# A change to a kernel

A Trainium2 kernel in raw Bass. Each change is traced through the code before it is run; then its result is given, and at the end why.

## The inputs

From the reference program:

~~~python
D_MODEL = 1024
BATCH = 1
SEQ = 1024
DEPTH = 2
DEC_BATCH = 8
DEC_SEQ = 8
PAST_LEN = 1024
PAGE_SIZE = 128
HEAD_DIM = 64
N_HEADS_A = 8
N_HEADS_B = 4
DIL_PAIRS = ((128, 1), (512, 4), (2048, 16))
WIN_MAX = 2048
Q_BLOCK = 128
ROPE_THETA = 500000.0
ROPE_DIM = HEAD_DIM // 4
A_W = N_HEADS_A * HEAD_DIM
B_W = N_HEADS_B * 2 * HEAD_DIM
D_IN = 3 * A_W + 3 * B_W
D_MIX = A_W + B_W
SPLITS = [A_W, 2 * A_W, 3 * A_W, 3 * A_W + B_W, 3 * A_W + 2 * B_W]
POOL_WINDOWS = (2, 4, 8, 16)
POOL_MAX = 16
POOL_STATE = POOL_MAX - 1
POOL_GROUP = D_MODEL // len(POOL_WINDOWS)
D_FF = -(-8 * D_MODEL // (3 * 256)) * 256
N_AB_LAYERS = (DEPTH + 1) // 2
N_POOL_LAYERS = DEPTH // 2
RMS_EPS = 1e-6
SUBLN_EPS = 1e-5
NEG = -1e30
kernel_name = 'hybrid_dilated_diff_pool_decoder_step'
_drawn_inputs = setup_inputs
def setup_inputs(seed: int = 0) -> dict:
    key = jax.random.key(seed)
    ks = jax.random.split(key, 24)
    f32 = jnp.float32
    n_pages = PAST_LEN // PAGE_SIZE
    n_phys = (5 * DEC_BATCH * n_pages + 3) // 4
    win = min(WIN_MAX, PAST_LEN)
    def nrm(k, shape, scale=1.0):
        return jax.random.normal(k, shape, f32) * scale
    perm = jax.random.permutation(ks[7], n_phys)[: DEC_BATCH * n_pages]
    page_table = perm.reshape(DEC_BATCH, n_pages).astype(jnp.int32)
    return {
        'x_prompt': nrm(ks[0], (BATCH, SEQ, D_MODEL)),
        'x_sample': nrm(ks[1], (DEC_BATCH, DEC_SEQ, D_MODEL)),
        'cache_k_b': nrm(ks[2], (N_AB_LAYERS, n_phys, PAGE_SIZE, N_HEADS_B, 2 * HEAD_DIM)),
        'cache_v_b': nrm(ks[3], (N_AB_LAYERS, n_phys, PAGE_SIZE, N_HEADS_B, 2 * HEAD_DIM)),
        'cache_win_k_a': nrm(ks[4], (N_AB_LAYERS, DEC_BATCH, win, N_HEADS_A, HEAD_DIM)),
        'cache_win_v_a': nrm(ks[5], (N_AB_LAYERS, DEC_BATCH, win, N_HEADS_A, HEAD_DIM)),
        'state_pool': nrm(ks[6], (N_POOL_LAYERS, DEC_BATCH, POOL_STATE, D_MODEL)),
        'page_table': page_table,
        'ln_mix': 1.0 + nrm(ks[8], (DEPTH, D_MODEL), 0.05),
        'ln_ffn': 1.0 + nrm(ks[9], (DEPTH, D_MODEL), 0.05),
        'ln_final': 1.0 + nrm(ks[10], (D_MODEL,), 0.05),
        'w_in': nrm(ks[11], (N_AB_LAYERS, D_MODEL, D_IN), D_MODEL ** -0.5),
        'w_out': nrm(ks[12], (N_AB_LAYERS, D_MIX, D_MODEL), D_MIX ** -0.5),
        'lambda_q1': nrm(ks[13], (N_AB_LAYERS, HEAD_DIM), 0.1),
        'lambda_k1': nrm(ks[14], (N_AB_LAYERS, HEAD_DIM), 0.1),
        'lambda_q2': nrm(ks[15], (N_AB_LAYERS, HEAD_DIM), 0.1),
        'lambda_k2': nrm(ks[16], (N_AB_LAYERS, HEAD_DIM), 0.1),
        'subln_g': 1.0 + nrm(ks[17], (N_AB_LAYERS, 2 * HEAD_DIM), 0.05),
        'pool_w': nrm(ks[18], (N_POOL_LAYERS, len(POOL_WINDOWS), POOL_GROUP, POOL_GROUP), POOL_GROUP ** -0.5),
        'pool_scale': 0.5 + nrm(ks[19], (N_POOL_LAYERS, D_MODEL), 0.05),
        'w_gate': nrm(ks[20], (DEPTH, D_MODEL, D_FF), D_MODEL ** -0.5),
        'w_up': nrm(ks[21], (DEPTH, D_MODEL, D_FF), D_MODEL ** -0.5),
        'w_down': nrm(ks[22], (DEPTH, D_FF, D_MODEL), D_FF ** -0.5),
    }
def setup_inputs(seed=0):
    import zlib
    import numpy as np
    out = dict(_drawn_inputs(seed))
    spreads = {}
    factors = {}
    for name, (base, spread) in spreads.items():
        noise = np.random.default_rng([zlib.crc32(name.encode()), seed]).standard_normal(out[name].shape)
        drawn = base * np.exp(spread * noise) if base else spread * noise
        out[name] = jnp.asarray(drawn.astype(out[name].dtype))
    for name, factor in factors.items():
        out[name] = (out[name] * factor).astype(out[name].dtype)
    return out
~~~

## The kernel

This version passes the check below. Parts that the changes do not touch are left out, as marked.

~~~python
from contextlib import ExitStack
import numpy as np
import concourse.bass as bass
from concourse import mybir
F32 = mybir.dt.float32
F32R = mybir.dt.float32r
I32 = mybir.dt.int32
ALU = mybir.AluOpType
ACT = mybir.ActivationFunctionType
AX = mybir.AxisListType
P = 128
D = 1024
KD = D // P
S = 1024
DB, T = 8, 8
NS = DB * T
NT = S + NS
# ... lines 18 to 20 left out
CH = ((0, 384), (384, 384), (768, 320))
NC = len(CH)
# ... lines 23 to 70 left out
    main, head, before, state, rows = [], [], [], [], []
# ... lines 72 to 81 left out
def build_step(nc, d):
    st = ExitStack()
    with st:
# ... lines 85 to 91 left out
        ident = persistent("ident", [P, P])
        ones = persistent("ones", [P, P])
        gains = persistent("gains", [P, 49])
        small = persistent("small", [P, 24])
        xn_at = at[0]
        xn = persistent("xn", [P, KD, 2, NT], F32R)
        rest = at[0]
        def placed(name, off, shape, dt=F32):
            return nc.alloc_sbuf_tensor_at(name, shape, dt, offset=off)
        ws = [placed("ws0", rest, [P, 2, 2048], F32R), placed("ws1", rest + 32768, [P, 2, 2048], F32R),
              placed("ws2", rest + 49152, [P, 2, 2048], F32R)]
        wraw = placed("wraw", rest + 16384, [P, 2, 2048])
# ... lines 104 to 110 left out
        wo3 = placed("wo3", rest + 65536, [P, 2, 2048], F32R)
# ... lines 112 to 124 left out
        osam = placed("osam", rest + 103552, [P, 2, 4, NS])
# ... lines 126 to 134 left out
        knT = placed("knT", q + 44032, [P, 2, 4, NS])
        dmask = placed("dmask", q + 46080, [P, 2, PAST + NS])
# ... lines 137 to 140 left out
        ptab = placed("ptab", rest + 105600, [1, DB * NPAGE], I32)
        qkv = placed("qkv", rest, [P, 2, 3, 8, 128])
        pmask = placed("pmask", rest + 24576, [P, 2, S])
        sm = placed("sm", rest + 32768, [P, 4, 2, S])
        pT = placed("pT", rest + 65536, [P, 2, 2, 8, P])
# ... lines 146 to 153 stand in the diff
        psq = placed("psq", rest + 49152, [P, 2, CW])
        prstd = placed("prstd", rest + 52224, [P, NT])
        pxf = placed("pxf", rest + 56576, [P, 4, CW])
        mix_gain = placed("mix_gain", xn_at, [P, KD, 2, NT])
# ... lines 158 to 163 left out
        ps = st.enter_context(nc.psum_tensor("ps", [P, 8, 512], F32))
        qs_dram = nc.dram_tensor("q_rows", [2, S, 512], F32, kind="Internal").ap()
        def sem(name):
            return st.enter_context(nc.semaphore(name))
# ... lines 168 to 200 left out
        unit_loaded = [sem(f"unit_loaded{i}") for i in range(2)]
        unit_hi = sem("unit_hi")
        unit_lo = sem("unit_lo")
# ... lines 204 to 208 left out
        group_done = sem("group_done")
# ... lines 210 to 233 left out
        dec_stored = sem("dec_stored")
# ... lines 235 to 240 left out
        scores_done = sem("scores_done")
        scores_masked = sem("scores_masked")
# ... lines 243 to 247 left out
        probs_turned = sem("probs_turned")
        probs_out_act = sem("probs_out_act")
        probs_out_dve = sem("probs_out_dve")
        values_done = sem("values_done")
        outputs_hi = sem("outputs_hi")
        outputs_lo = sem("outputs_lo")
        head_squares_ready = sem("head_squares_ready")
# ... lines 255 to 261 stand in the diff
        bands_loaded = sem("bands_loaded")
        rows_turned = sem("rows_turned")
        rows_squared = sem("rows_squared")
# ... lines 265 to 285 left out
        def unit_src(kind, layer, b):
            if kind == "out":
                return d["w_out"][0].rearrange("(k p) n -> p k n", p=P)[:, :, b * 256:(b + 1) * 256]
            if kind == "gate":
                return d["w_gate"][layer].rearrange("(k p) n -> p k n", p=P)[:, :, bass.ts(b, 256)]
            if kind == "up":
                return d["w_up"][layer].rearrange("(k p) n -> p k n", p=P)[:, :, bass.ts(b, 256)]
            if kind == "down":
                return d["w_down"][layer].rearrange("(b j p) n -> b p j n", p=P, j=2)[b]
            return d["pool_w"][0].rearrange("g (k p) n -> p (g k) n", p=P)
# ... lines 296 to 307 left out
        NORM_BUF = {1: (csq, crstd, cxf), 3: (psq, prstd, pxf)}
# ... lines 309 to 312 left out
        def gate_up_part(n, first):
            return (n % 2, n // 2) if first else divmod(n, NC)
# ... lines 315 to 320 left out
            return mix_gain[:, :, 0, 768:896]
        ROPE0 = {0: 0, 1: 9, 3: 18, 4: 27}
        def T2(par, n):
# ... lines 324 to 337 stand in the diff
            return pair, pair // 4, i, P * (i + 1)
        def head_rows(s):
            return slice(64 * s, 64 * s + 64)
        def turn_groups(u):
            pair, mix, i, n = unit_at(u)
            return [(s, k0, min(4, i + 1 - k0)) for k0 in range(0, i + 1, 4) for s in range(1 if mix else 2)]
        def next_round(step):
            pair, i = divmod(step, 8)
            return (pair + 1, i - 3) if pair < 7 and 3 <= i < 7 else None
        group_number, group_emptied, act_groups, dve_groups = {}, [], {}, {}
# ... lines 348 to 378 left out
        def prompt_dve(dve):
            tt, ts, stt = dve.tensor_tensor, dve.tensor_scalar, dve.scalar_tensor_tensor
            def masked(u):
                pair, mix, i, n = unit_at(u)
# ... lines 383 to 401 left out
            def combine(u):
                pair, mix, i, n = unit_at(u)
# ... lines 404 to 408 left out
            def gather(u):
                pair, mix, i, n = unit_at(u)
                if mix:
                    return
                if u >= 2:
                    dve.wait_ge(values_done, u - 1)
                for s, k0, cnt in turn_groups(u):
                    if s == 0:
                        t = group_number[(u, s, k0)]
                        dve.wait_ge(probs_turned, t + 1)
                        dve.tensor_copy(pT[:, u % 2, s, k0:k0 + cnt], turned_blocks(t, cnt)).then_inc(probs_out_dve, 1)
            def k_copy(pair, r):
                t = group_number[("qk", pair, r)]
                half = r % 2
                dve.wait_ge(probs_turned, t + 1)
                dve.tensor_copy(qk[:, pair % 2, 1, 512 * half:512 * half + 512], ps[:, 4 + t % 2]).then_inc(qk_ready[1], 1)
            def low(pair, g):
                if pair < 4:
                    dve.wait_ge(outputs_hi, 2 * pair + g + 1)
                    o = xn[:, pair, :, g * 512:(g + 1) * 512]
                    tt(o[:, 1], ps[:, 6 + g], o[:, 0].bitcast(F32), ALU.subtract).then_inc(outputs_lo, 1)
# ... lines 430 to 432 left out
            for step in range(UNITS + OUT_LAG):
                if 0 <= step - TURN_LAG < UNITS:
                    gather(step - TURN_LAG)
                if 0 <= step - 1 < UNITS:
                    weights(step - 1)
                if step < UNITS:
                    masked(step)
                if 0 <= step - 1 < UNITS:
                    combine(step - 1)
                if step < UNITS and next_round(step) and next_round(step)[1] >= 2:
                    k_copy(*next_round(step))
# ... lines 444 to 449 stand in the diff
                for s in range(2):
                    st_ = pstat[:, u % 4, s]
                    act.wait_ge(scores_masked, 2 * u + s + 1)
                    act.activation(sm[:, u % 4, s, 0:n], sm[:, u % 4, s, 0:n], ACT.Exp, bias=st_[:, 0:1],
                                   scale=-1.0, accum_out=st_[:, 2:3]).then_inc(exps_ready, 1)
            def gather(u):
                mix = unit_at(u)[1]
                if u >= 2:
                    act.wait_ge(values_done, u - 1)
                for s, k0, cnt in turn_groups(u):
                    if s or mix:
                        t = group_number[(u, s, k0)]
                        act.wait_ge(probs_turned, t + 1)
                        act.activation(pT[:, u % 2, s, k0:k0 + cnt], turned_blocks(t, cnt), ACT.Copy).then_inc(probs_out_act, 1)
            def q_copy(pair, r):
                t = group_number[("qk", pair, r)]
                act.wait_ge(probs_turned, t + 1)
                act.activation(qk[:, pair % 2, 0, 512 * r:512 * r + 512], ps[:, 4 + t % 2], ACT.Copy, scale=-0.125).then_inc(qk_ready[0], 1)
# ... lines 468 to 487 stand in the diff
                if t >= 2:
                    pe.wait_ge(*group_emptied[t - 2])
            def turn_qk(pair, r):
                part, half = divmod(r, 2)
                t = group_number[("qk", pair, r)]
# ... lines 493 to 495 left out
                for i in range(4):
                    q_ = pe.transpose(ps[:, 4 + t % 2, i * P:(i + 1) * P], qkv[:, pair % 2, part, 4 * half + i], ident[:])
                q_.then_inc(probs_turned, 1)
            def score_pieces(u):
                return [(c0, s) for c0 in range(0, unit_at(u)[3], 512) for s in range(2)]
            def scores(u, pieces):
                pair, mix, i, n = unit_at(u)
# ... lines 503 to 510 left out
                for c0, s in pieces:
                    w = min(512, n - c0)
                    rows = head_rows(s)
                    q_ = mm(ps[:, score_bank(i, s) + c0 // 512, 0:w], qk[rows, pair % 2, 0, i * P:(i + 1) * P],
# ... lines 515 to 517 left out
            def turn_p(u, groups):
                pair, mix, i, n = unit_at(u)
                if mix:
                    pe.wait_ge(probs_combined, u - 31)
                for s, k0, cnt in groups:
# ... lines 523 to 526 left out
                    for k in range(k0, k0 + cnt):
                        q_ = pe.transpose(ps[:, 4 + t % 2, (k - k0) * P:(k - k0 + 1) * P], sm[:, u % 4, s, k * P:(k + 1) * P], ident[:])
                    q_.then_inc(probs_turned, 1)
            def values(u):
                pair, mix, i, n = unit_at(u)
# ... lines 532 to 534 left out
                if i % 4 == 0 and pair:
                    pe.wait_ge(outputs_hi, 2 * (pair - 1) + g + 1)
                    if pair <= 4:
                        pe.wait_ge(outputs_lo, 2 * (pair - 1) + g + 1)
# ... lines 539 to 541 left out
                for kt in range(i + 1):
                    for s in range(1 if mix else 2):
                        rows = slice(0, P) if mix else head_rows(s)
                        q_ = mm(ps[rows, 6 + g, (i % 4) * P:(i % 4 + 1) * P], qkv[:, pair % 2, 2, kt, rows], pT[:, u % 2, s, kt],
                                start=(kt == 0), stop=(kt == i))
                q_.then_inc(values_done, 1)
            for r in range(4):
                turn_qk(0, r)
# ... lines 550 to 555 stand in the diff
                    first = 1 if unit_at(u)[1] else 2
                    turn_p(u, groups[:first])
                    scores(step, pieces[2:])
                    if groups[first:]:
                        turn_p(u, groups[first:])
                else:
# ... lines 562 to 569 stand in the diff
        TWOS = (PAIRS - 1) // 2
        @block.sync
        def _(sp):
            sp.dma_start(ident[:], const("ident")).then_inc(consts_loaded, 16)
            for i in range(9):
                n = P if i < 8 else NS
                if i >= 3:
                    sp.wait_ge(input_transposed, i - 2)
                src = d["x_prompt"][0, i * P:(i + 1) * P] if i < 8 else d["x_sample"].rearrange("b t n -> (b t) n")
                sp.dma_start(xin[0:n, i % 3], src).then_inc(input_rows_loaded[i % 3], 16)
                if i == 1:
                    for name, r0, rows in (("ln_mix", 0, 16), ("ln_ffn", 16, 16), ("ln_final", 32, 8), ("pool_scale", 40, 8),
                                           ("subln_g", 48, 1)):
                        src = d[name] if name == "ln_final" else d[name].rearrange("l n -> (l n)")
                        sp.dma_start(grow[r0:r0 + rows], src.rearrange("(k p) -> k p", p=P)).then_inc(consts_loaded, 16)
# ... lines 585 to 638 left out
            sp.wait_ge(dec_values_done, 2 * DB - 3)
            load_window(DB - 1, vraw, "cache_win_v_a", dec_v_loaded)
            sp.wait_ge(dec_values_done, 2 * DB - 2)
            load_pages(pages, vraw, "cache_v_b", dec_v_loaded)
            sp.wait_ge(sample_rows_stored, 16 * (2 + 2 * DB))
            sp.wait_ge(dec_values_done, 2 * DB - 1)
            sp.wait_ge(dec_k_turned, 8 * (2 * DB - 1))
            for slot in rows_stored:
                sp.wait_ge(slot, 16 * 6 * NTILE // 3)
            for pair in range(8):
                mix, j = divmod(pair, 4)
                kn, vn = ("o_kb_p", "o_vb_p") if mix else ("o_wk_p", "o_wv_p")
                srcs = (qs_dram[mix].rearrange("(i p) n -> p i n", p=P),
                        d[kn][0, 0].rearrange("(i p) h n -> p i (h n)", p=P),
                        d[vn][0, 0].rearrange("(i p) h n -> p i (h n)", p=P))
                if pair >= 2:
                    sp.wait_ge(probs_turned, group_number[("qk", pair - 2, 3)] + 1)
                for a in range(2):
                    sp.dma_start(qkv[:, pair % 2, a], srcs[a][:, :, j * P:(j + 1) * P]).then_inc(qk_loaded[pair % 2], 16)
                if pair == 0:
                    for m, name in enumerate(("maskA", "maskB")):
                        sp.dma_start(pmask[:, m], const(name)).then_inc(mask_loaded, 16)
# ... lines 661 to 673 stand in the diff
                    for kind in kinds:
                        load(kind, layer, b, unit_of(layer, kind, b), raw_slot(layer, kind, b, par))
                block_loads(layer, 0, ("gate", "up"))
# ... lines 677 to 682 left out
                if layer == 0:
                    load("pool", 0, 0, 37, 1)
# ... lines 685 to 688 left out
                    sp.wait_ge(group_done, POOL_A)
# ... lines 690 to 692 left out
            for i in range(9):
                n = P if i < 8 else NS
                sp.wait_ge(out_rows_ready, i + 1)
                dst = d["o_y_p"][0, i * P:(i + 1) * P] if i < 8 else d["o_y_s"].rearrange("b t n -> (b t) n")
# ... lines 697 to 700 left out
        def _(pool):
            for g in range(6):
                rot = ROPE0.get(g)
                for i in range(8):
# ... lines 705 to 709 left out
                    dst = (qs_dram[g // 3, i * P:(i + 1) * P] if g % 3 == 0 else
# ... lines 711 to 717 left out
                if g in (4, 5):
                    dst = d["o_kb_s" if g == 4 else "o_vb_s"][0].rearrange("b t h n -> (b t) (h n)")
                    pool.dma_start(dst, toks[:, g]).then_inc(sample_rows_stored, 16)
                if g in (1, 2):
                    dst = d["o_wk_s" if g == 1 else "o_wv_s"][0].rearrange("b t h n -> b t (h n)")
                    for b in range(DB):
                        pool.dma_start(dst[b, PAST - T:PAST], toks[b * T:(b + 1) * T, g]).then_inc(sample_rows_stored, 16)
            pool.wait_ge(sample_rows_stored, 16 * (2 + 2 * DB))
            def move_window(b):
                for src, dst in (("cache_win_k_a", "o_wk_s"), ("cache_win_v_a", "o_wv_s")):
                    a, o = (d[n][0, bass.ds(b, 1)].rearrange("a t h n -> (a t) (h n)") for n in (src, dst))
                    pool.dma_start(o[0:PAST - T], a[T:PAST]).then_inc(windows_moved, 16)
            for u in range(UNITS):
                pair, mix, i, n = unit_at(u)
                if i == 3:
                    pool.wait_ge(mask_loaded, 32)
                    move_window(pair)
                for s in range(1 if mix else 2):
# ... lines 736 to 741 stand in the diff
            for i in range(9):
                rows = Y(i).rearrange("p (k n) -> p k n", n=P)
                n = P if i < 8 else NS
                pool.wait_ge(rows_scaled, i + 1)
                pool.tensor_tensor(rows, rows, pool_gain()[0:n], ALU.mult).then_inc(rows_ready, 1)
            pool.wait_ge(rows_ready, 9)
            pool.dma_start(d["o_pl_p"][0, 0], Y(7)[P - STATE:P]).then_inc(state_stored, 16)
            for b in range(DB):
# ... lines 750 to 752 left out
        def _(act):
            for i in range(9):
                n = P if i < 8 else NS
                act.wait_ge(input_transposed, i + 1)
                act.activation(x[:, :, i * P:i * P + n], T2(i % 2, n), ACT.Copy).then_inc(x_ready, 1)
            act.wait_ge(lambda_dots, 2)
            act.activation(small[0:1, 2:4], small[0:1, 0:2], ACT.Exp).then_inc(lambda_exps, 1)
            def square(r, k):
                for c, (c0, cn) in enumerate(CH if k == KD - 1 else ((0, NT),)):
# ... lines 762 to 764 left out
                    dst = sq[:, k % 2, c0:c0 + cn] if k else rstd[:]
# ... lines 766 to 810 left out
            def to_osam(b, m):
                act.wait_ge(dec_combined, b * 2 + (m + 1))
                act.activation(osam[:, m, :, bass.ds(b * T, T)], ps[:, 3, 256:288].rearrange("p (j t) -> p j t", t=T),
                               ACT.Copy).then_inc(dec_stored, 1)
# ... lines 815 to 830 left out
            with act.Fori(1, DB - 1) as b:
                dec_act(b, 0)
                dec_act(b, 1)
            dec_act(DB - 1, 0)
            dec_act(DB - 1, 1, True)
# ... lines 836 to 865 stand in the diff
                        act.wait_ge(group_done, b * ADD_PER + FFN_A[layer])
                    elif isinstance(b, int) and b == 0:
                        if layer:
                            act.wait_ge(band_done, 24 if kind == "up" else 16)
                            if kind == "up":
                                act.wait_ge(state_stored, 160)
                        else:
                            act.wait_ge(group_done, 20 if kind == "up" else 18)
                    else:
                        act.wait_ge(gate_up_done, b * GU_PER + FFN_G[layer])
                    hi(unit_of(layer, kind, b), raw_slot(layer, kind, b, par), ws[KINDS.index(kind)])
            def hidden(layer, b, par):
                g0 = b * GU_PER + FFN_G[layer]
                first = isinstance(b, int) and b == 0
                act.wait_ge(group_done, FFN_A[layer] if first else b * ADD_PER + (FFN_A[layer] - ADD_PER))
                for n in range(GU_PER + 1):
# ... lines 882 to 887 left out
                    if n >= 1:
# ... lines 889 to 891 left out
                        act.activation(hh[:, par, j, 0, c0:c0 + cn], act_h[:, (n - 1) % 2, 0:cn], ACT.Copy).then_inc(hidden_hi, 1)
# ... lines 893 to 898 left out
            def ffn(layer):
# ... lines 900 to 905 left out
                hidden(layer, 0, 0)
                ffn_hi(layer, 1, ("gate", "up"))
                with act.Fori(0, TWOS - 1) as i:
# ... lines 909 to 916 stand in the diff
                act.activation(NORM_BUF[r][1][:, c0:c0 + cn], ps[:, chunk_sum_bank(c), 0:cn], ACT.Sqrt, bias=small[:, 8:9],
                               scale=1.0 / D).then_inc(roots_ready, 1)
            def chunk_hi(r, f):
                c, k = divmod(f, KD)
                c0, cn = CH[c]
                act.wait_ge(norm_pieces, HL0[r] + f + 1)
                act.activation(xn[:, k, 0, c0:c0 + cn], NORM_BUF[r][2][:, f % 4, 0:cn], ACT.Copy).then_inc(norm_hi, 1)
            def chunk_square(r, c, k):
                c0, cn = CH[c]
                sq_, sums, _ = NORM_BUF[r]
                act.wait_ge(group_added, ADD0[r] + KD * c + k + 1)
                fold = 7 * c + k - 1
                if k and fold >= 2:
# ... lines 930 to 936 stand in the diff
                if c and k == 2:
                    chunk_root(1, c - 1)
                if c and 3 <= k < 7:
                    chunk_hi(1, KD * (c - 1) + 2 * (k - 3))
                    chunk_hi(1, KD * (c - 1) + 2 * (k - 3) + 1)
                if idx == 20:
                    ffn_hi(0, 0, ("gate",))
                if idx == 22:
# ... lines 945 to 949 left out
            act.wait_ge(group_done, LAST_0)
            hi(37, 1, wpool)
            def row_square(i):
                n = P if i < 8 else NS
                act.wait_ge(rows_turned, i + 1)
                act.activation(Y(i), R2(i % 2, n), ACT.Square, accum_out=ytstat[0:n, i, 0:1]).then_inc(rows_squared, 1)
                act.wait_ge(rows_squared, i + 1)
                act.activation(ytstat[0:n, i, 1:2], ytstat[0:n, i, 0:1], ACT.Sqrt, bias=small[0:n, 8:9],
                               scale=1.0 / D).then_inc(rows_rooted, 1)
# ... lines 959 to 1009 left out
        def _(dve):
# ... lines 1011 to 1108 left out
            def dec_dve(b, m, final):
# ... lines 1110 to 1116 left out
                ts(dstat[:, m, 1:2], dstat[:, m, 0:1], -0.125, None, ALU.mult).then_inc(dec_negmax, 1)
# ... lines 1118 to 1122 left out
                dve.reciprocal(dstat[:, m, 3:4], dstat[:, m, 2:3]).then_inc(dec_recip, 1)
                dve.wait_ge(dec_recip, dd + 1)
                mix_w = (dmix[:, 1, 0:32], comb[:, 2]) if m else (dmix[:, 0], comb[:, 0:2].rearrange("p a n -> p (a n)"))
                ts(*mix_w, dstat[:, m, 3:4], None, ALU.mult).then_inc(dec_weights, 1)
# ... lines 1127 to 1132 left out
            with dve.Fori(0, DB - 1) as b:
                dec_dve(b, 0, False)
                dec_dve(b, 1, False)
            dec_dve(DB - 1, 0, True)
            dec_dve(DB - 1, 1, True)
# ... lines 1138 to 1146 stand in the diff
                fold = 7 * c + k - 1
                dve.wait_ge(squares_ready, SQ0[r] + KD * c + k + 1)
                if k > 1:
                    dve.wait_ge(squares_added, FD0[r] + fold)
                tt(sums[:, c0:c0 + cn], sums[:, c0:c0 + cn], sq_[:, fold % 2, 0:cn], ALU.add).then_inc(squares_added, 1)
            def chunk_recip(r, c):
                c0, cn = CH[c]
                sums = NORM_BUF[r][1]
                dve.wait_ge(roots_ready, RT0[r] + c + 1)
                dve.reciprocal(sums[:, c0:c0 + cn], sums[:, c0:c0 + cn]).then_inc(rstd_ready, 1)
            def chunk_piece(r, f):
                c, k = divmod(f, KD)
                c0, cn = CH[c]
                _, sums, pieces = NORM_BUF[r]
# ... lines 1161 to 1164 left out
                stt(pieces[:, f % 4, 0:cn], x[:, k, c0:c0 + cn], gains[:, GAIN[r] + k:GAIN[r] + k + 1], sums[:, c0:c0 + cn],
                    ALU.mult, ALU.mult).then_inc(norm_pieces, 1)
            def chunk_low(r, f):
                c, k = divmod(f, KD)
                c0, cn = CH[c]
                dve.wait_ge(norm_hi, HL0[r] + f + 1)
                tt(xn[:, k, 1, c0:c0 + cn], NORM_BUF[r][2][:, f % 4, 0:cn], xn[:, k, 0, c0:c0 + cn].bitcast(F32),
                   ALU.subtract).then_inc(norm_lo, 1)
            def chunk_rest(r, c):
                chunk_recip(r, c)
                for f in range(KD * c, KD * c + KD):
                    chunk_piece(r, f)
                    if f >= KD * c + 2:
# ... lines 1178 to 1198 stand in the diff
                c0, cn = CH[c]
                dst = x[:, k, c0:c0 + cn]
                dve.wait_ge(group_done, a + 1)
                if scale is None:
                    tt(dst, ps[:, 4 + idx % 4, 0:cn], dst, ALU.add).then_inc(group_added, 1)
                else:
                    stt(dst, ps[:, 4 + idx % 4, 0:cn], scale, dst, ALU.mult, ALU.add).then_inc(group_added, 1)
            def hidden(layer, b, par):
                g0 = b * GU_PER + FFN_G[layer]
                first = isinstance(b, int) and b == 0
                for n in range(GU_PER + 1):
                    if n < GU_PER:
# ... lines 1211 to 1214 left out
                        tt(act_h[:, n % 2, 0:cn], act_s[:, n % 2, 0:cn], ps[:, 2 * (n % 2) + 1, 0:cn], ALU.mult).then_inc(hidden_ready, 1)
                    if n >= 1:
# ... lines 1217 to 1220 left out
                        tt(o[:, 1], act_h[:, (n - 1) % 2, 0:cn], o[:, 0].bitcast(F32), ALU.subtract).then_inc(hidden_lo, 1)
# ... lines 1222 to 1225 left out
            def adds(layer, b, splits=()):
                for idx in range(ADD_PER):
                    add(b * ADD_PER + (FFN_A[layer] + idx), idx, *divmod(idx, NC))
                    if splits and idx in (2, 6):
                        ffn_lo(layer, splits[0], ("gate", "up")[idx == 6], splits[1])
            def ffn(layer):
# ... lines 1232 to 1237 left out
                ffn_lo(layer, 1, "gate")
                ffn_lo(layer, 1, "up")
                with dve.Fori(0, TWOS - 1) as i:
# ... lines 1241 to 1252 stand in the diff
                if c:
                    f = KD * (c - 1) + 2 * (k - 3)
                    if k == 2:
# ... lines 1256 to 1269 left out
            def row_invert(i):
                n = P if i < 8 else NS
                dve.wait_ge(rows_rooted, i + 1)
                dve.reciprocal(ytstat[0:n, i, 2:3], ytstat[0:n, i, 1:2]).then_inc(rows_inverted, 1)
# ... lines 1274 to 1342 left out
        def _(pe):
# ... lines 1344 to 1403 left out
            def dec_scores(b, m):
# ... lines 1405 to 1410 left out
                for a in range(3):
                    for jp in range(4):
                        mv = knT[:, m, jp] if a == 2 else dkT[:, jp, a * 512:(a + 1) * 512]
                        q_ = mm(ps[32 * jp:32 * jp + 32, a, 0:(64 if a == 2 else 512)], qcur[:, m, jp], mv, start=True, stop=True)
# ... lines 1415 to 1423 left out
            def dec_values(b, m):
# ... lines 1425 to 1428 left out
                for j in range(9):
                    for jp in range(4):
# ... lines 1431 to 1433 left out
                        q_ = mm(ps[rows, 3, 0:P], w, v, start=(j == 0), stop=(j == 8))
                q_.then_inc(dec_values_done, 1)
            def dec_combine(dd, m):
# ... lines 1437 to 1440 left out
                else:
                    for hf in range(2):
                        h64 = slice(64 * hf, 64 * hf + 64)
                        q_ = mm(ps[h64, 3, 256:288], dom[:, h64], dmix[:, 0, 32 * hf:32 * hf + 32], start=True, stop=True)
                    q_.then_inc(dec_combined, 1)
# ... lines 1446 to 1460 left out
            with pe.Fori(1, DB - 1) as b:
                dec_step(b, 0)
                dec_step(b, 1)
            dec_step(DB - 1, 0)
# ... lines 1465 to 1478 stand in the diff
                product(ps[:, 4 + idx % 4, 0:cn], pairs).then_inc(group_done, 1)
# ... lines 1480 to 1496 stand in the diff
                first = isinstance(b, int) and b == 0
                pe.wait_ge(unit_lo, unit_of(layer, "gate" if first else "up", b) + 1)
                for n in range(GU_PER):
# ... lines 1500 to 1505 left out
                    elif n == 0:
# ... lines 1507 to 1509 left out
                    for a_ in range(2):
                        if first and n == 0 and a_:
                            chunk_sum(1 + 2 * layer, 2)
                        if first and n == 0 and a_:
                            pe.wait_ge(unit_lo, unit_of(layer, "up", 0) + 1)
                        q_ = product(ps[:, 2 * (n % 2) + a_, 0:CH[c][1]],
                                     [(lambda a, k=k: ws[a_][:, a, k * 256 + j * P:k * 256 + j * P + P], moving(k, c)) for k in range(KD)])
                    q_.then_inc(gate_up_done, 1)
            def turn_rows(i):
# ... lines 1519 to 1522 left out
                for k in range(KD):
                    q_ = pe.transpose(R2(i % 2, n)[:, k * P:(k + 1) * P], x[:, k, i * P:i * P + n], ident[:])
                q_.then_inc(rows_turned, 1)
            def turn_out(i):
# ... lines 1527 to 1530 left out
                for k in range(KD):
                    q_ = pe.transpose(R2(i % 2, n)[:, k * P:(k + 1) * P], x[:, k, i * P:i * P + n], ident[:])
                q_.then_inc(out_turned, 1)
            def down(layer, b, par):
# ... lines 1535 to 1537 left out
                for idx in range(ADD_PER):
                    kt, c = divmod(idx, NC)
                    if last:
                        c, kt = divmod(idx, KD)
# ... lines 1542 to 1634 left out
~~~

## The check

Each version is built for the chip and then run in the instruction-level simulator with its race detector on. The run must end, and the outputs must be finite and agree with the reference within bounds. A version can fail by a data race, a semaphore race, a deadlock, NaN or inf, wrong values, a read of memory that it has not written, or a refusal by the build. The simulator fills memory that was never written with NaN and refuses most reads of bytes that still belong to an earlier tile. The race detector takes semaphore waits and drains, with what follows from them, as order. Queue order serves between TensorE's matmuls and transposes, except in the row-tile case below; on another engine it does not order a compute instruction's write after an earlier compute instruction's read, whatever the distance. It also counts as data races, when nothing orders them, two engines on one PSUM bank and 32-partition quadrant, reads included; two matmuls from different row tiles of one tiling mode into one bank and quadrant; and two Pool instructions in which different Q7 cores both read or both write the same 16 partitions, the cores being counted from each operand's start partition. A wait on an engine's compute instruction covers its earlier compute instructions. Most reads of SBUF or PSUM bytes last written under another tensor's name are refused, padding included.

## Change 1, to the kernel above

~~~diff
--- before.py
+++ after.py
@@ -146,8 +146,12 @@
         qk = placed("qk", xn_at + 4 * 2 * NT * 4, [P, 2, 2, S])
         ob = placed("ob", rest + 81920, [P, 4, S])
         pstat = placed("pstat", rest + 102400, [P, 4, 2, 4])
-        osq = placed("osq", rest + 73728, [P, 2, 512])
-        orms = placed("orms", rest + 65536, [P, 4, 512])
+        osq = placed("osq", xn_at + 6 * 2 * NT * 4, [P, 4, NT])
+        ssq = placed("ssq", xn_at + 4 * 2 * NT * 4 + 2048, [P, 4 * NS])
+        srms = placed("srms", xn_at + 5 * 2 * NT * 4 + 2048, [P, 4 * NS])
+        diag = placed("diag", rest + 98304, [P, 8, P])
+        obstat = placed("obstat", rest + 102528, [P, 3, 32])
+        wraw0 = placed("wraw0", rest + 8192, [P, 2048])
         yt = (placed("yt0", rest, [P, 4, D]), placed("yt1", rest + 32768, [P, 4, D]), placed("yt2", rest + 65536, [NS, 1, D]))
         stin = placed("stin", rest + 69632, [DB * STATE, D])
         wpool = placed("wpool", rest + 82944, [P, 2, 2048], F32R)
@@ -255,7 +259,14 @@
         head_squares_summed = sem("head_squares_summed")
         head_roots = sem("head_roots")
         head_recips = sem("head_recips")
+        head_diags = sem("head_diags")
+        head_spread = sem("head_spread")
         head_scaled = sem("head_scaled")
+        sample_squares_ready = sem("sample_squares_ready")
+        sample_squares_summed = sem("sample_squares_summed")
+        sample_root = sem("sample_root")
+        sample_recip = sem("sample_recip")
+        sample_scaled = sem("sample_scaled")
         attn_hi = sem("attn_hi")
         attn_lo = sem("attn_lo")
         state_loaded = sem("state_loaded")
@@ -324,14 +335,20 @@
             return ps[:, 2 * par:2 * par + 2].rearrange("p a (k n) -> p (a k) n", n=P)[:, :, 0:n]
         def R2(par, n):
             return ps[0:n, 2 * par:2 * par + 2].rearrange("p a n -> p (a n)")
-        def b_chunk(w):
-            c, hd = divmod(w, 4)
-            if c == 2:
-                return osam[:, 1, hd], NS, S
-            return ob[:, hd, c * 512:(c + 1) * 512], 512, c * 512
+        def head_chunk(w):
+            g, hd = divmod(w, 4)
+            return g, hd, ob[:, hd, g * 512:(g + 1) * 512], xn[:, 4 + hd, :, g * 512:(g + 1) * 512]
+        def squares_of(w):
+            g, hd, _, _ = head_chunk(w)
+            return osq[:, hd, g * 512:(g + 1) * 512], 2 * hd + g + 1
+        def spread_bank(w):
+            return 1 + w % 3
+        def raw_of(n, slot):
+            return wraw0[:] if isinstance(n, int) and n == 0 else wraw[:, slot]
         def raw_count(n, slot):
             return 16 * (n // 2 + 1) if isinstance(n, int) else n * 8 + (8 if slot else 16)
         UNITS = 64
+        HEADS = 4
         TURN_LAG, VALUE_LAG, OUT_LAG = 3, 4, 5
         def unit_at(u):
             pair, i = divmod(u, 8)
@@ -444,6 +461,49 @@
                 done = step - OUT_LAG
                 if done >= 0 and done % 4 == 3:
                     low(done // 8, done // 4 % 2)
+                if step == UNITS - 1:
+                    unit_low(dve, 0, 0, ws[0])
+                if step == UNITS:
+                    head_recip(dve, 0)
+        def unit_high(act, n, slot, dst):
+            act.wait_ge(unit_loaded[slot], raw_count(n, slot))
+            act.activation(dst[:, 0], raw_of(n, slot), ACT.Copy).then_inc(unit_hi, 1)
+        def unit_low(dve, n, slot, dst):
+            dve.wait_ge(unit_hi, n + 1)
+            dve.tensor_tensor(dst[:, 1], raw_of(n, slot), dst[:, 0].bitcast(F32), ALU.subtract).then_inc(unit_lo, 1)
+        def head_recip(dve, g):
+            dve.wait_ge(head_roots, g + 1)
+            dve.reciprocal(obstat[:, 1, 16 * g:16 * g + 16], obstat[:, 0, 16 * g:16 * g + 16]).then_inc(head_recips, 1)
+        def head_scale(dve, w):
+            _, _, src, _ = head_chunk(w)
+            dve.wait_ge(head_spread, w + 1)
+            dve.scalar_tensor_tensor(src, src, small[:, 7:8], ps[:, spread_bank(w)], ALU.mult, ALU.mult).then_inc(head_scaled, 1)
+        def head_low(dve, w):
+            _, _, src, o = head_chunk(w)
+            dve.wait_ge(attn_hi, w + 2)
+            dve.tensor_tensor(o[:, 1], src, o[:, 0].bitcast(F32), ALU.subtract).then_inc(attn_lo, 1)
+        def head_high(act, w):
+            _, _, src, o = head_chunk(w)
+            act.wait_ge(head_scaled, w + 1)
+            act.activation(o[:, 0], src, ACT.Copy).then_inc(attn_hi, 1)
+        def head_root(act, g):
+            act.wait_ge(head_squares_summed, g + 1)
+            act.activation(obstat[:, 0, 16 * g:16 * g + 16], ps[:, 0, 16 * g:16 * g + 16], ACT.Sqrt, bias=small[:, 9:10],
+                           scale=1.0 / P).then_inc(head_roots, 1)
+        def head_sums(pe, w):
+            src, ready = squares_of(w)
+            pe.wait_ge(head_squares_ready, ready)
+            for t in range(4):
+                q_ = pe.matmul(ps[:, 0, 4 * w + t:4 * w + t + 1], src[:, t * P:(t + 1) * P], ones[:, 0:1], start=True, stop=True)
+            if w % 4 == 3:
+                q_.then_inc(head_squares_summed, 1)
+        def head_broadcast(pe, w):
+            pe.wait_ge(head_diags, w + 1)
+            if w >= 3:
+                pe.wait_ge(head_scaled, w - 2)
+            for t in range(4):
+                q_ = pe.matmul(ps[:, spread_bank(w), t * P:(t + 1) * P], ones[:], diag[:, 4 * (w % 2) + t], start=True, stop=True)
+            q_.then_inc(head_spread, 1)
         def prompt_act(act):
             def exponentials(u):
                 pair, mix, i, n = unit_at(u)
@@ -468,20 +528,40 @@
             def out(pair, g):
                 mix, j = divmod(pair, 4)
                 act.wait_ge(values_done, 8 * pair + 4 * g + 4)
+                if mix:
+                    act.activation(osq[:, j, g * 512:(g + 1) * 512], ps[:, 6 + g], ACT.Square).then_inc(head_squares_ready, 1)
                 dst = ob[:, j, g * 512:(g + 1) * 512] if mix else xn[:, j, 0, g * 512:(g + 1) * 512]
                 act.activation(dst, ps[:, 6 + g], ACT.Copy).then_inc(outputs_hi, 1)
             for r in range(2):
                 q_copy(0, r)
-            for step in range(UNITS + OUT_LAG):
+            for step in range(UNITS):
                 if 0 <= step - TURN_LAG < UNITS:
                     gather(step - TURN_LAG)
-                if step < UNITS:
-                    exponentials(step)
-                if step < UNITS and next_round(step) and next_round(step)[1] < 2:
+                exponentials(step)
+                if next_round(step) and next_round(step)[1] < 2:
                     q_copy(*next_round(step))
                 done = step - OUT_LAG
                 if done >= 0 and done % 4 == 3:
                     out(done // 8, done // 4 % 2)
+                if step == 60:
+                    act.wait_ge(dec_stored, 2 * DB)
+                    act.wait_ge(scores_done, 56)
+                    act.activation(ssq[:], osam[:, 1].rearrange("p j n -> p (j n)"), ACT.Square).then_inc(sample_squares_ready, 1)
+                if step == 62:
+                    unit_high(act, 0, 0, ws[0])
+            out(7, 0)
+            gather(61)
+            head_root(act, 0)
+            gather(62)
+            act.wait_ge(sample_squares_summed, 1)
+            act.activation(srms[:], ps[:, 0, 256:512], ACT.Sqrt, bias=small[:, 9:10], scale=1.0 / P).then_inc(sample_root, 1)
+            gather(63)
+            act.activation(xn[:, 0:4, 0, S:NT], osam[:, 0], ACT.Copy).then_inc(attn_hi, 1)
+            for w in range(2):
+                head_high(act, w)
+            out(7, 1)
+            for w in range(2, 4):
+                head_high(act, w)
         def prompt_pe(pe):
             mm = pe.matmul
             def bank_free(t):
@@ -550,6 +630,10 @@
             for step in range(UNITS + VALUE_LAG):
                 pieces = score_pieces(step) if step < UNITS else []
                 scores(step, pieces[:2])
+                if step == UNITS:
+                    pe.wait_ge(scores_masked, 2 * UNITS)
+                    for w in range(3):
+                        head_sums(pe, w)
                 if 0 <= step - TURN_LAG < UNITS:
                     u = step - TURN_LAG
                     groups = turn_groups(u)
@@ -562,8 +646,16 @@
                     scores(step, pieces[2:])
                 if step < UNITS and next_round(step):
                     turn_qk(*next_round(step))
+                if step == UNITS:
+                    head_sums(pe, 3)
+                    pe.wait_ge(sample_squares_ready, 1)
+                    pe.matmul(ps[:, 0, 256:512], ones[:], ssq[:], start=True, stop=True).then_inc(sample_squares_summed, 1)
+                if step >= UNITS + 2:
+                    head_broadcast(pe, step - UNITS - 2)
                 if 0 <= step - VALUE_LAG < UNITS:
                     values(step - VALUE_LAG)
+            for w in range(2, 4):
+                head_broadcast(pe, w)
         def TK(j):
             return ps[:, 4 + j % 2].rearrange("p (k n) -> p k n", n=P)
         KINDS = ("gate", "up", "down")
@@ -661,13 +753,18 @@
                 if pair >= 2:
                     sp.wait_ge(values_done, 8 * (pair - 1))
                 sp.dma_start(qkv[:, pair % 2, 2], srcs[2][:, :, j * P:(j + 1) * P]).then_inc(v_loaded[pair % 2], 16)
-            sp.wait_ge(values_done, UNITS)
             def load(kind, layer, b, n, slot):
                 if not (isinstance(n, int) and n < 2):
                     sp.wait_ge(unit_lo, n - 1)
                 k = {"down": 2, "pool": 8}.get(kind, 8)
-                sp.dma_start(wraw[:, slot].rearrange("p (k n) -> p k n", k=k), unit_src(kind, layer, b)).then_inc(unit_loaded[slot], 16)
-            for u in range(4):
+                sp.dma_start(raw_of(n, slot).rearrange("p (k n) -> p k n", k=k), unit_src(kind, layer, b)).then_inc(unit_loaded[slot], 16)
+            sp.wait_ge(probs_turned, group_number[("qk", 7, 3)] + 1)
+            sp.wait_ge(values_done, UNITS - 8)
+            load("out", 0, 0, 0, 0)
+            sp.wait_ge(scores_masked, 2 * UNITS)
+            load("out", 0, 1, 1, 1)
+            sp.wait_ge(values_done, UNITS)
+            for u in range(2, 4):
                 load("out", 0, u, u, u % 2)
             for layer in range(2):
                 def block_loads(layer, b, kinds, par=0):
@@ -736,6 +833,14 @@
                     pool.wait_ge(weight_ready, 2 * u + s + 1)
                     buf = sm[:, u % 4, s, 0:n]
                     pool.tensor_tensor(buf, buf, pstat[:, u % 4, s, 3:4].to_broadcast([P, n]), ALU.mult).then_inc(probs_ready, 1)
+            for w in range(8):
+                pool.wait_ge(head_recips, w // 4 + 1)
+                if w >= 2:
+                    pool.wait_ge(head_spread, w - 1)
+                for t in range(4):
+                    r = pool.tensor_tensor(diag[:, 4 * (w % 2) + t], ident[:],
+                                           obstat[:, 1, 4 * w + t:4 * w + t + 1].to_broadcast([P, P]), ALU.mult)
+                r.then_inc(head_diags, 1)
             pool.wait_ge(windows_moved, 32 * DB)
             pool.dma_start(d["o_pl_s"][0][:, 0:STATE - T], d["state_pool"][0][:, T:STATE]).then_inc(state_stored, 16)
             pool.wait_ge(bands_loaded, 32)
@@ -836,30 +941,17 @@
             out_rows(2 * DB - 1)
             to_osam(DB - 1, 1)
             prompt_act(act)
-            act.activation(xn[:, 0:4, 0, S:NT], osam[:, 0], ACT.Copy).then_inc(attn_hi, 1)
             def hi(n, slot, dst):
-                act.wait_ge(unit_loaded[slot], raw_count(n, slot))
-                act.activation(dst[:, 0], wraw[:, slot], ACT.Copy).then_inc(unit_hi, 1)
-            for w in range(14):
-                if w < 12:
-                    if w >= 2:
-                        act.wait_ge(head_squares_summed, w - 1)
-                    src, n, _ = b_chunk(w)
-                    act.wait_ge(outputs_hi, 16)
-                    act.activation(osq[:, w % 2, 0:n], src, ACT.Square).then_inc(head_squares_ready, 1)
-                if 1 <= w < 13:
-                    src, n, _ = b_chunk(w - 1)
-                    act.wait_ge(head_squares_summed, w)
-                    if w >= 5:
-                        act.wait_ge(head_scaled, w - 4)
-                    act.activation(orms[:, (w - 1) % 4, 0:n], ps[:, (w - 1) % 2, 0:n], ACT.Sqrt, bias=small[:, 9:10],
-                                   scale=1.0 / P).then_inc(head_roots, 1)
-                if w >= 2:
-                    src, n, t0 = b_chunk(w - 2)
-                    act.wait_ge(head_scaled, w - 1)
-                    act.activation(xn[:, 4 + (w - 2) % 4, 0, t0:t0 + n], src, ACT.Copy).then_inc(attn_hi, 1)
-                if w in (5, 9):
-                    hi(w // 4 - 1, w // 4 - 1, ws[w // 4 - 1])
+                unit_high(act, n, slot, dst)
+            hi(1, 1, ws[1])
+            head_root(act, 1)
+            hi(2, 0, ws[2])
+            for w in range(4, 7):
+                head_high(act, w)
+            hi(3, 1, wo3)
+            head_high(act, 7)
+            act.wait_ge(sample_scaled, 1)
+            act.activation(xn[:, 4:8, 0, S:NT], osam[:, 1], ACT.Copy).then_inc(attn_hi, 1)
             def ffn_hi(layer, b, kinds, par=0):
                 for kind in kinds:
                     if kind == "down":
@@ -909,8 +1001,6 @@
                     two(i, False)
                 two(TWOS - 1, True)
                 ffn_hi(layer, PAIRS - 1, ("down",))
-            hi(2, 0, ws[2])
-            hi(3, 1, wo3)
             def chunk_root(r, c):
                 c0, cn = CH[c]
                 act.wait_ge(squares_summed, RT0[r] + c + 1)
@@ -930,7 +1020,7 @@
                     act.wait_ge(squares_added, FD0[r] + fold - 1)
                 act.activation(sq_[:, fold % 2, 0:cn] if k else sums[:, c0:c0 + cn], x[:, k, c0:c0 + cn],
                                ACT.Square).then_inc(squares_ready, 1)
-            act.wait_ge(attn_lo, 13)
+            act.wait_ge(attn_lo, 9)
             for idx in range(ADD_PER):
                 c, k = divmod(idx, KD)
                 chunk_square(1, c, k)
@@ -1138,9 +1228,13 @@
             prompt_dve(dve)
             dve.wait_ge(attn_hi, 1)
             tt(xn[:, 0:4, 1, S:NT], osam[:, 0], xn[:, 0:4, 0, S:NT].bitcast(F32), ALU.subtract).then_inc(attn_lo, 1)
+            for w in range(5):
+                if w < 4:
+                    head_scale(dve, w)
+                if w:
+                    head_low(dve, w - 1)
             def lo(n, slot, dst):
-                dve.wait_ge(unit_hi, n + 1)
-                tt(dst[:, 1], wraw[:, slot], dst[:, 0].bitcast(F32), ALU.subtract).then_inc(unit_lo, 1)
+                unit_low(dve, n, slot, dst)
             def chunk_fold(r, c, k):
                 c0, cn = CH[c]
                 sq_, sums, _ = NORM_BUF[r]
@@ -1178,21 +1272,13 @@
                         chunk_low(r, f - 2)
                 chunk_low(r, KD * c + 6)
                 chunk_low(r, KD * c + 7)
-            for w in range(13):
-                if w < 12:
-                    src, n, _ = b_chunk(w)
-                    root = orms[:, w % 4, 0:n]
-                    dve.wait_ge(head_roots, w + 1)
-                    dve.reciprocal(root, root).then_inc(head_recips, 1)
-                    dve.wait_ge(head_recips, w + 1)
-                    stt(src, src, small[:, 7:8], root, ALU.mult, ALU.mult).then_inc(head_scaled, 1)
-                if w >= 1:
-                    src, n, t0 = b_chunk(w - 1)
-                    dve.wait_ge(attn_hi, w + 1)
-                    o = xn[:, 4 + (w - 1) % 4, :, t0:t0 + n]
-                    tt(o[:, 1], src, o[:, 0].bitcast(F32), ALU.subtract).then_inc(attn_lo, 1)
-                if w in (6, 10):
-                    lo(w // 4 - 1, w // 4 - 1, ws[w // 4 - 1])
+            lo(1, 1, ws[1])
+            samples = osam[:, 1].rearrange("p j n -> p (j n)")
+            dve.wait_ge(sample_root, 1)
+            dve.reciprocal(srms[:], srms[:]).then_inc(sample_recip, 1)
+            dve.wait_ge(sample_recip, 1)
+            stt(samples, samples, small[:, 7:8], srms[:], ALU.mult, ALU.mult).then_inc(sample_scaled, 1)
+            head_recip(dve, 1)
             def ffn_lo(layer, b, kind, par=0):
                 lo(unit_of(layer, kind, b), raw_slot(layer, kind, b, par), ws[KINDS.index(kind)])
             def add(a, idx, k, c, scale=None):
@@ -1241,12 +1327,24 @@
                     two(i, False)
                 two(TWOS - 1, True)
                 ffn_lo(layer, PAIRS - 1, "down")
-            lo(2, 0, ws[2])
-            lo(3, 1, wo3)
             for idx in range(ADD_PER):
                 c, k = divmod(idx, KD)
                 add(idx, idx, k, c)
-                if k >= 2:
+                if idx == 1:
+                    lo(2, 0, ws[2])
+                if 1 <= idx < 5:
+                    head_scale(dve, 3 + idx)
+                if 2 <= idx < 6:
+                    head_low(dve, 2 + idx)
+                if idx == 3:
+                    lo(3, 1, wo3)
+                if idx == 5:
+                    dve.wait_ge(attn_hi, 10)
+                    tt(xn[:, 4:8, 1, S:NT], osam[:, 1], xn[:, 4:8, 0, S:NT].bitcast(F32), ALU.subtract).then_inc(attn_lo, 1)
+                if c == 0 and k >= 6:
+                    for late in range(3 * k - 17, 3 * k - 14):
+                        chunk_fold(1, 0, late)
+                elif c and k >= 2:
                     chunk_fold(1, c, k - 1)
                 elif c and k == 0:
                     chunk_fold(1, c - 1, KD - 1)
@@ -1465,14 +1563,6 @@
             dec_step(DB - 1, 1, True)
             dec_combine(2 * DB - 1, 1)
             prompt_pe(pe)
-            def head_squares(chunks):
-                for w in chunks:
-                    _, n, _ = b_chunk(w)
-                    pe.wait_ge(head_squares_ready, w + 1)
-                    if w >= 2:
-                        pe.wait_ge(head_roots, w - 1)
-                    mm(ps[:, w % 2, 0:n], ones[:], osq[:, w % 2, 0:n], start=True, stop=True).then_inc(head_squares_summed, 1)
-            head_squares(range(8))
             def group(a, idx, cn, pairs):
                 if not isinstance(a, int) or a >= 4:
                     pe.wait_ge(group_added, a - 3)
@@ -1480,17 +1570,39 @@
             def moving(k, c):
                 c0, cn = CH[c]
                 return lambda a: xn[:, k, a, c0:c0 + cn]
+            def first_out_group():
+                c0, cn = CH[0]
+                pe.wait_ge(*group_emptied[-2])
+                pe.wait_ge(*group_emptied[-1])
+                for k in range(KD):
+                    if k >= HEADS:
+                        pe.wait_ge(attn_lo, k - HEADS + 2)
+                    for q_, (a, b_) in enumerate(((1, 0), (0, 1), (0, 0))):
+                        r = mm(ps[:, 4, 0:cn], ws[0][:, a, k * 256:k * 256 + P], xn[:, k, b_, c0:c0 + cn], start=(k == 0 and q_ == 0),
+                               stop=(k == KD - 1 and q_ == 2))
+                r.then_inc(group_done, 1)
             for idx in range(ADD_PER):
                 c, kt = divmod(idx, KD)
                 u, e = divmod(kt, 2)
-                if idx == 1:
-                    head_squares(range(8, 12))
                 if c and kt == 2:
-                    pe.wait_ge(head_roots, 12)
+                    pe.wait_ge(head_roots, 2)
+                    pe.wait_ge(sample_root, 1)
+                    pe.wait_ge(head_scaled, 8)
                     chunk_sum(1, c - 1)
                 pe.wait_ge(unit_lo, u + 1)
-                if kt == 0:
-                    pe.wait_ge(attn_lo, 5 + 4 * c)
+                if idx == 0:
+                    pe.wait_ge(outputs_lo, 8)
+                    first_out_group()
+                    continue
+                if idx == 1:
+                    for w in range(4, 8):
+                        head_sums(pe, w)
+                if 2 <= idx < 6:
+                    head_broadcast(pe, idx + 2)
+                if 2 <= idx < 4:
+                    pe.wait_ge(outputs_hi, 13 + idx)
+                if c and kt == 0:
+                    pe.wait_ge(attn_lo, 8 + c)
                 group(idx, idx, CH[c][1], [(lambda a, k=k: (*ws, wo3)[(0, 1, 2, 3)[u]][:, a, k * 256 + e * P:k * 256 + e * P + P], moving(k, c)) for k in range(KD)])
             def hidden(layer, b):
                 g0 = b * GU_PER + FFN_G[layer]
~~~

### Trace

1. Hunks in diff order.
 - Placements: `osq`, `ssq`, `srms` move into `xn`; `diag`, `obstat`, `wraw0` are new; `orms` goes.
 - Semaphores: `head_diags`, `head_spread` and five `sample_*`.
 - Helpers: `head_chunk`, `squares_of`, `spread_bank` (banks 1 to 3), `raw_of`.
 - DVE tail: `unit_low` of unit 0 at step 63, `head_recip(0)` at step 64; helpers for DVE, ACT and PE.
 - ACT: Square from banks 6/7 into `osq`, `ssq` at step 60, unit 0 at step 62, a hand-unrolled tail.
 - PE: `head_sums` and a sample matmul into bank 0 at step 64, `head_broadcast` from step 66.
 - SP: units 0 and 1 load earlier. Pool: `diag` products.
 - ACT, DVE and PE out-projection: heads 4 to 7 interleaved; `attn_lo` totals 10; folds of chunk 0 postponed.

2. Bytes of the new names. One k of `xn` is 2*1088*4 = 8704. `qk` holds xn_at+34816 to 51200. `osq` starts at 52224 and ends at 69632, the end of `xn`, so it is clear of `qk`. `ssq` is 36864 to 37888, which is `qk[:, 0, 0, 512:768]`. `srms` is 45568 to 46592, inside `qk[:, 1, 0]`. `ob` ends at rest+98304, `diag` runs to 102400, `pstat` to 102528, `obstat` to 102912, and `osam` starts at 103552. No printed live tensors collide in `rest`.

3. Is `ssq` written while pair 6's q is still read? ACT has just run `exponentials(60)`, whose `act.wait_ge(scores_masked, 2 * u + s + 1)` implies the scores of unit 60, and PE takes matmuls in order. Pair 6 is finished. `srms` is written after `act.wait_ge(sample_squares_summed, 1)`, and that matmul follows every score on PE.

4. `wraw0` spans rest+8192 to 16384: pair 6's v and pair 7's q. SP first has `sp.wait_ge(probs_turned, group_number[("qk", 7, 3)] + 1)` and `sp.wait_ge(values_done, UNITS - 8)`, which cover both. `ws[0][:, 1]` is the same 8192 bytes, so `unit_low` runs element for element in place, after `unit_hi`. Unit 1 overwrites `pmask` after `scores_masked` 128. Unit 2 waits `values_done` 64 before taking pair 7's k and v. `unit_loaded[0]` goes 16, then 32, and the second load waits `unit_lo` 1, which follows the first wait. These close.

5. PE step 64, bank by bank. `pe.wait_ge(scores_masked, 2 * UNITS)` frees banks 0 to 3 from DVE. `head_sums(0..2)` write bank 0 columns 0 to 11. After `turn_p(61)`, `head_sums(pe, 3)` writes columns 12 to 15, and its last matmul does `head_squares_summed` 0 to 1. Its operand wait is `squares_of(3)` = 2*3+0+1 = 7, the Square of `out(7, 0)`. That needs `values_done` 60, given at PE step 63, so it is reachable.

6. The next PE instructions are `pe.wait_ge(sample_squares_ready, 1)` and `pe.matmul(ps[:, 0, 256:512], ones[:], ssq[:], ...)`. The wait was met by ACT at step 60. So PE goes from the increment straight into another write of bank 0, on all 128 partitions.

7. Who reads bank 0 then? ACT runs `out(7, 0)`, `gather(61)`, `head_root(act, 0)`. The last waits only `act.wait_ge(head_squares_summed, g + 1)`, value 1, and reads `ps[:, 0, 16 * g:16 * g + 16]`, columns 0 to 15 of the same bank. Does anything put this read after the sample matmul? `sample_squares_summed` is waited for only after `gather(62)`, later on ACT. `gather(61)` waits `values_done` 60 and `probs_turned` of unit 61, both earlier on PE than `head_sums(3)`.

8. Does anything put the matmul after the read? PE would need `head_roots` 1 or something behind it. Its only wait between the two is `sample_squares_ready`, which ACT gave before. `head_diags`, which depends on `head_recips`, is first waited for at step 66. So neither order is held. Disjoint columns do not help: the Trainium skill's page "PSUM — Partial Sum Buffer" states that a TensorE write and a ScalarE access in one bank and 32-partition quadrant collide even at disjoint columns. That is a data race.

9. Remaining bank 0 uses. The `srms` Sqrt reads columns 256 to 511 after `sample_squares_summed`. PE's next write there is `head_sums(4)` at idx 1, behind `pe.wait_ge(attn_lo, k - HEADS + 2)`, up to 5. `attn_lo` follows `attn_hi` from ACT after that Sqrt, so this is ordered. `head_root(1)` is followed by `chunk_sum`, which waits `head_roots` 2, `sample_root` 1 and `head_scaled` 8. Only the first pair is open.

10. Banks 1 to 3: `head_broadcast(3)` reuses bank 1 after `head_scaled` 1, and so on. `diag` slots of w are reused after `head_spread` w-1. Banks 6 and 7: groups 2 and 3 wait `outputs_hi` 15 and 16. Bank 4 and 5 wait for both last `group_emptied` entries.

11. `osq` against `xn`: `head_high(2)` writes `xn[:, 6, 0, 0:512]`, the bytes of `osq[:, 0, 0:512]`, after `head_scaled` 3, hence after the broadcasts and sums. `head_high(5)` covers `srms` after `head_scaled` 6, which DVE gives after `sample_scaled`; the stt itself precedes it through `head_scale` waiting on PE's idx 2 work, and DVE's own `attn_hi`/`head_roots` chain also passes.

12. Step 11's last clause is loose. The firmer line is that `head_scaled` is incremented by a later DVE compute instruction, and a wait on an engine's compute instruction covers its earlier compute instructions.

13. Deadlock. DVE stops at `head_recip(0)` at step 64, after `weights(63)`. ACT reaches `head_root(0)` from `turn_p(61)`, whose banks were emptied by `gather(60)` at ACT step 63. Pool's last `probs_ready` needs only `weights(63)`. PE step 66 waits `head_diags` 1, reachable. `lo(3)` at idx 3 needs `hi(3)` behind `head_high(6)`, which needs `head_scale(6)`, issued just before. Folds 1 to 3 at k = 6 and 4 to 6 at k = 7 match ACT's `squares_added` waits. No cycle appears. Positions of `csq`, `crstd`, `cxf` are left out.

14. Weighing: values, space and progress hold in the printed lines. The one fault is bank 0 at the end of attention: the sample matmul against `head_root(0)`, unordered on every schedule. The forecast is a data race, reported as a PSUM bank conflict between PE and ACT.

Verdict before the run: it fails with a data race (chance of passing: 6 in 100).

### Result

The version failed with a data race.

~~~text
PsumBankConflict: PSUM bank conflict (core 0): Activation READ(ps) and the earlier PE WRITE(ps) both use PSUM bank 0, partitions 0-31, and nothing orders them: the earlier instruction is PE instruction #3997 and engine Activation is only synchronized with PE instructions through #3996.
Prior Instruction I-10565 :  PE Matmult wait:S[sample_squares_ready]>=1 out=[dt.float32@ps_set+256:[[4096, 128], [1, 256]]] in=[dt.float32@ssq_105_set:[[256, 128], [1, 256]], dt.float32@ones_51_set:[[128, 128], [1, 128]]] start_tensor_calc=True stop_tensor_calc=True tile_size=(128, 128) tile_position=(0, 0)  update:S[sample_squares_summed]++1
Current Instruction I-2288 : ACT Activation wait:S[head_squares_summed]>=1 out=[dt.float32@obstat_108_set:[[96, 128], [1, 16]]] in=[dt.float32@ps_set:[[4096, 128], [1, 16]], dt.float32@small_53_set+9:[[24, 128], [1, 1]], 0.0078125, 0] func=ActivationFunctionType.Sqrt  update:S[head_roots]++1
~~~

## Trying a fix

Steps 6 to 8 found this fault. PE instruction #3997 is the sample matmul that increments `sample_squares_summed`; `head_squares_summed` synchronizes Activation only through #3996, so the Sqrt of `head_root(act, 0)` meets it in bank 0. The existing wait belongs before that Sqrt.

~~~diff
--- before.py
+++ after.py
@@ -552,7 +552,7 @@
             out(7, 0)
             gather(61)
+            act.wait_ge(sample_squares_summed, 1)
             head_root(act, 0)
             gather(62)
-            act.wait_ge(sample_squares_summed, 1)
             act.activation(srms[:], ps[:, 0, 256:512], ACT.Sqrt, bias=small[:, 9:10], scale=1.0 / P).then_inc(sample_root, 1)
             gather(63)
~~~

The sample matmul now precedes both Sqrt reads of bank 0. It needs only `sample_squares_ready`, given at ACT step 60, so the earlier wait adds no cycle. The next PE write there, `head_sums(4)`, follows `attn_lo` 2 to 5 and thus both reads. The matmul leaves columns 0 to 15 intact, and no count changes. The left-out norm buffers and `chunk_sum_bank` could still hide a second fault, which is the main remaining risk. Chance of passing: 82 in 100.

The patched version passed the check.

The run confirms that the moved wait removes the race and brings no deadlock or wrong value in the simulator; the patched version was not run on a chip. It cures the fault and keeps the whole change. It gives up only the overlap of `head_root(act, 0)` with the sample matmul, which one bank forbids anyway. A PE wait for `head_roots` 1 before that matmul is another place to mend; no run tested it.

## Why change 1 failed

Two engines in one PSUM bank and 32-partition quadrant need an order between them, whatever columns they touch: the message and the PSUM skill page state this. Of PE's own instructions, a wait on PE's increment covers only those PE issued up to it.

Before the change, `pe.wait_ge(head_roots, w - 1)` held PE back before it reused a bank.

A chip would be exposed too: by that page such an overlap raises `PSUM_COLLISION`, and readers mostly get wrong data. Whether the two overlap in time there is not run.

The trace in hindsight. Steps 6 to 8 decided it, and they hold.

Step 11 is false in "head_scale waiting on PE's idx 2 work". `head_high(5)` needs `head_scale(5)`, fed by `head_broadcast(pe, idx + 2)` at idx 3; step 12's replacement argument holds.

Step 1 is false in "`osq`, `ssq`, `srms` move into `xn`": only `osq` existed before, `ssq` and `srms` being new names. Its "heads 4 to 7" is also false: those are chunks w 4 to 7, the second 512 columns of heads 0 to 3.

The passing run of the patched version settles the doubts on aliasing and deadlock, as far as the check sees them. Step 13 left the positions of `csq`, `crstd` and `cxf` open.

To carry over. When a PE increment frees a PSUM bank for another engine to read, check whether PE's next instructions write that same bank and 32-partition quadrant, in any columns. Each such write needs an order against the read, for example: PE waits for the read before it writes, or, where the write leaves the columns read intact, the reader waits for that write too.
